# A change to a kernel

A Trainium2 kernel in raw Bass. Each change is traced through the code before it is run; then its result is given, and at the end why.

## The inputs

From the reference program:

~~~python
D_MODEL = 1024
BATCH = 1
SEQ = 512
DEPTH = 1
N_META = 16
HEAD_DIM = 64
SWA_Q_HEADS = D_MODEL // (2 * HEAD_DIM)
SWA_KV_HEADS = max(SWA_Q_HEADS // 4, 1)
SWA_GROUP = SWA_Q_HEADS // SWA_KV_HEADS
FOX_HEADS = D_MODEL // (2 * HEAD_DIM)
SWA_Q_W = SWA_Q_HEADS * HEAD_DIM
SWA_KV_W = SWA_KV_HEADS * HEAD_DIM
FOX_W = FOX_HEADS * HEAD_DIM
D_MIX = SWA_Q_W + FOX_W
OFF_QA = SWA_Q_W
OFF_KA = OFF_QA + SWA_KV_W
OFF_VA = OFF_KA + SWA_KV_W
OFF_QB = OFF_VA + FOX_W
OFF_KB = OFF_QB + FOX_W
OFF_VB = OFF_KB + FOX_W
D_PROJ = OFF_VB + FOX_HEADS
WINDOW = 128
BLOCK = 128
N_BUCKETS = 32
MAX_DISTANCE = 128
D_FF = -(-8 * D_MODEL // (3 * 256)) * 256
EPS = 1e-6
NEG_INF = -1e30
DEPTH_2 = 2
CONF_WIDTH = 512
CONF_KERNEL = 31
SC_WIDTH = 512
SC_KERNEL = 3
MLA_HEADS = 8
QK_NOPE = 64
QK_ROPE = 32
V_HEAD = 64
Q_LORA = 384
KV_LORA = 256
MLA_WIDTH = MLA_HEADS * V_HEAD
ROPE_THETA = 10000.0
Q_BLOCK = 128
N_BRANCH = 3
LN_EPS = 1e-5
RMS_EPS = 1e-6
ADA_SCALE = 0.5
def setup_inputs(seed=0):
    out = dict(first_inputs(seed))
    for name, value in second_inputs(seed + 1).items():
        if name != "x":
            out[name + "_2"] = value
    return out
def setup_inputs(seed=0):
    import zlib
    import numpy as np
    out = dict(_drawn_inputs(seed))
    spreads = {}
    factors = {'sinks': 8.0,
     'b_ada_2': 4.742,
     'conv_a_w_2': 3.335,
     'conv_a_b_2': 8.0,
     'ln_a_g_2': 8.0,
     'ln_a_b_2': 8.0,
     'w_a_out_2': 3.112,
     'q_norm_g_2': 8.0,
     'kv_norm_g_2': 8.0,
     'w_uq_2': 8.0,
     'w_ukv_2': 5.327,
     'w_c_out_2': 5.282}
    for name, (base, spread) in spreads.items():
        noise = np.random.default_rng([zlib.crc32(name.encode()), seed]).standard_normal(out[name].shape)
        drawn = base * np.exp(spread * noise) if base else spread * noise
        out[name] = __import__('jax').numpy.asarray(drawn.astype(out[name].dtype))
    for name, factor in factors.items():
        out[name] = (out[name] * factor).astype(out[name].dtype)
    return out
~~~

## The kernel

This version passes the check below. Parts that the changes do not touch are left out, as marked.

~~~python
import math
from contextlib import ExitStack
import numpy as np
import concourse.bass as bass
from concourse import mybir
ALU = mybir.AluOpType
ACT = mybir.ActivationFunctionType
AX = mybir.AxisListType
F32 = mybir.dt.float32
F32R = mybir.dt.float32r
I32 = mybir.dt.int32
P = 128
T = 512
NM = 16
D = 1024
KD = D // P
DH = 64
HEADS = 8
# ... lines 19 to 26 left out
MLA_SCALE = (64 + 32) ** -0.5
# ... lines 28 to 33 left out
S_IN, S_OUT, S_GU, S_DOWN = 0, 9, 13, 35
# ... lines 35 to 51 left out
class Tally:
    def __init__(self, base=0):
        self.base, self.n = base, 0
    def add(self, k=1):
        self.n += k
    def val(self, extra=0):
        return self.base + (self.n + extra)
# ... lines 59 to 65 left out
    def __init__(self, eng, sem, base=0):
        self.eng, self.sem, self.base, self.n = eng, sem, base, 0
# ... lines 68 to 88 left out
FOX_BATCHES = BATCHES // 2
S_Q2, S_QA, S_OF, S_OW = 6, 7, 9, 11
# ... lines 91 to 96 stand in the diff
    n1 = KD * (Q2_TILES + QA_TILES)
    if i < n1:
        t = i // KD
        return t, i % KD, KD, S_Q2 + t // 2, t % 2
    t = (i - n1) // 4
    return Q2_TILES + QA_TILES + t, (i - n1) % 4, 4, S_OF + t // 4, t % 4
def tiles_ended(j):
    return [dense_step(i)[0] for i in range(dense_until(j - 1), dense_until(j))
            if dense_step(i)[1] == dense_step(i)[2] - 1]
# ... lines 106 to 127 left out
def program(nc, a, out):
    ctx = ExitStack()
    with ctx:
# ... lines 131 to 141 left out
        def sem(name):
            return ctx.enter_context(nc.semaphore(name))
# ... lines 144 to 146 left out
        Xh = sb_at("Xh", [P, KD, T], F32R, o_xh)
# ... lines 148 to 150 left out
        Xl = sb_at("Xl", [P, KD, T], F32R, o_xl)
# ... lines 152 to 160 left out
        vec1 = sb("vec1", [P, 4 * KD])
# ... lines 162 to 172 left out
        Rx = sb_at("Rx", [P, NM + T], F32, o_r - 4 * NM)
# ... lines 174 to 193 left out
        Qb = sb("Qb", [P, HEADS, T])
        Qa = sb("Qa", [P, 4, T])
        o_kb = at[0]
        Kb = sb("Kb", [P, HEADS, NM + T])
# ... lines 198 to 201 left out
        y1 = sb_at("y1", [P, KD, T], F32, o_qb)
# ... lines 203 to 289 left out
        def bank(b, n=T, p0=0, p1=P, c0=0):
            return ps[p0:p1, b * T + c0:b * T + c0 + n]
# ... lines 292 to 302 left out
        first_in = sem("first_in")
        meta_in = sem("meta_in")
# ... lines 305 to 313 stand in the diff
        w_landed = [sem(f"w_landed{i}") for i in range(NBUF)]
        w_hi_done = sem("w_hi_done")
        w_lo_done = sem("w_lo_done")
        tile_full = sem("tile_full")
        slot_done = sem("slot_done")
        bank_read = [sem("bank_read0"), sem("bank_read1")]
# ... lines 320 to 329 left out
        r_copied = sem("r_copied")
# ... lines 331 to 353 left out
        va_copied = sem("va_copied")
# ... lines 355 to 378 left out
        late_y = sem("late_y")
# ... lines 380 to 412 left out
        def _(sp):
# ... lines 414 to 419 left out
            for g in range(1, N_SLOTS):
                if g >= NBUF:
                    sp.wait_ge(slot_done, g - NBUF + 1)
# ... lines 423 to 428 left out
            sp.wait_ge(out_done, 128)
# ... lines 430 to 436 stand in the diff
                nc.gpsimd.memset(pad, 0.0).then_inc(pads_zero, 1)
# ... lines 438 to 464 left out
            nc.gpsimd.memset(Qb[DH:P, :, :], 0.0).then_inc(rows_zero, 1)
# ... lines 466 to 472 left out
            pool.wait_ge(cum_done, 2)
# ... lines 474 to 479 stand in the diff
                pool.dma_start(ada_w[:, t % 2, :], a["w_ada"][t, :, :]).then_inc(adaw_in[t % 2], 16)
# ... lines 481 to 485 left out
            for L in range(LAYERS):
# ... lines 487 to 494 left out
                nc.gpsimd.tensor_copy(K[DH:P, :, :], krope[DH:P, 0:1, :].to_broadcast([DH, HEADS, T])
# ... lines 496 to 510 left out
        def _(pe):
# ... lines 512 to 516 left out
            def mm3(o_, whi, wlo, xhi, xlo, start, stop):
                nc.tensor.matmul(o_, whi, xhi, start=start, stop=False)
                nc.tensor.matmul(o_, whi, xlo, start=False, stop=False)
                return nc.tensor.matmul(o_, wlo, xhi, start=False, stop=stop)
# ... lines 521 to 527 left out
            def pair_tile(g, j, fills, xwait=None, xh=Xh[:, :, :], xl=Xl[:, :, :], lag=0):
# ... lines 529 to 535 left out
            def pair_slot(g, fills, xwait=None):
                split_ready(g)
                for j in range(2):
                    last = pair_tile(g, j, fills, xwait if j == 0 else None)
                    last.then_inc(tile_full if j == 0 else slot_done, 1)
# ... lines 541 to 564 left out
            def bias_row(hd):
                if hd:
                    pe.wait_ge(brow_done, hd)
                else:
                    pe.wait_ge(v_read, 1)
                    pe.wait_ge(tabb_done, 1)
                for o_, c in ((bank(4, ROW_W), slice(0, ROW_W)), (bank(5, ROW_M), slice(ROW_W, ROW))):
                    nc.tensor.matmul(o_, tabb_hi[:, hd, :], onehot_r[:, c], start=True, stop=False)
                    last = nc.tensor.matmul(o_, tabb_lo[:, hd, :], onehot_r[:, c], start=False, stop=True)
                last.then_inc(brow_full, 1)
# ... lines 575 to 578 left out
            def keys_tile(g, j, rows, last_row):
# ... lines 580 to 586 left out
                last.then_inc(tile_full if j == 0 else slot_done, 1)
# ... lines 588 to 601 left out
            for k in range(KD):
                pe.wait_ge(lo_done, k + 1)
                split_ready(0, k // 2)
                for j, half in ((0, 1), (1, 1), (0, 0), (1, 0)):
# ... lines 606 to 608 left out
                    last = mm3(bank(2 * j + half, HALF), whi, wlo, *joined(k, half), k == 0, k == KD - 1)
                    if k == KD - 1 and half == 0:
                        last.then_inc(tile_full if j == 0 else slot_done, 1)
            pe.wait_ge(wf_split, 1)
            for half in range(2):
                for k in range(KD):
                    if half == 0 and k == 4:
                        first_sums()
                    last = mm3(bank(B_O + half, HALF, 0, 8), wf_hi[:, k, :], wf_lo[:, k, :], *joined(k, half),
# ... lines 618 to 623 stand in the diff
            nc.tensor.transpose(bank(5, P, 0, NM), va[:, 0:NM], ident[:, :]).then_inc(va_turned, 1)
            split_ready(1)
# ... lines 626 to 636 left out
            for g in (3, 4):
                split_ready(g)
                for t in range(NB):
                    if g == 3 and t % 2 == 0:
                        pe.wait_ge(bank_read[t // 2], fills.f[t // 2].val())
# ... lines 642 to 647 left out
                    if g == 4:
                        last.then_inc(tile_full, 1)
# ... lines 650 to 656 left out
                last.then_inc(slot_done, 1)
# ... lines 658 to 667 left out
            for j in range(2):
                pe.wait_ge(v_read, 2 + j)
                pair_tile(5, j, fills, None, Xh1[:, :, NM:NM + T], Xl1[:, :, NM:NM + T], 1 - j
                          ).then_inc(tile_full if j == 0 else slot_done, 1)
            def buffer(j, c0, n, p1=P):
                return ps[0:p1, 2 * T * (1 + j % 2) + c0:2 * T * (1 + j % 2) + c0 + n]
            def fox_scores(j):
                hd = batch_head(j)
                for b, n, c0, _ in batch_columns(j):
# ... lines 677 to 680 left out
                    else:
                        last = nc.tensor.matmul(buffer(j, c0, n), q, Kb[:, hd, 0:n], start=True, stop=True)
                return last
            def swa_scores(j):
                i, kv = (j - FOX_BATCHES) // 4, j % 2
                for b, n, c0, _ in batch_columns(j):
                    q = Qa[:, i, b * P:(b + 1) * P]
# ... lines 688 to 694 left out
            def scores(j):
                if j >= 2:
                    pe.wait_ge(pt_done, j - 1)
# ... lines 698 to 708 stand in the diff
                units = batch_columns(j)
                for i, (_, _, _, r0) in enumerate(units):
# ... lines 711 to 717 left out
            def values(j):
# ... lines 719 to 726 left out
                for e in range(2):
                    hd = batch_head(j - 1 + e)
                    cols = slice(P + DH * hd, P + DH * (hd + 1)) if hd < HEADS else slice(DH * e, DH * (e + 1))
                    head = bank(B_O + j // 4 % 2, T, DH * e, DH * (e + 1)).rearrange("p (b q) -> p b q", b=NB)
# ... lines 731 to 735 left out
                while m_ < len(turned):
# ... lines 737 to 740 left out
                    for e, (cols, head, both) in enumerate(heads):
                        last = nc.tensor.matmul(both if n == 2 else head[:, b, :], V[:, k, cols],
# ... lines 743 to 750 stand in the diff
                for i in range(done, until):
                    tile, k, n, g, j = dense_step(i)
# ... lines 753 to 755 left out
                    if g < S_OF:
                        whi, wlo = w(g, k * 2 * P + j * P)
                        xh, xl = Xh1[:, k, NM:NM + T], Xl1[:, k, NM:NM + T]
                    else:
                        if tile == Q2_TILES + QA_TILES:
# ... lines 761 to 763 left out
                    last = mm3(bank(tile % 2), whi, wlo, xh, xl, k == 0, k == n - 1)
                    if k == n - 1:
                        last.then_inc(slot_done if j == (1 if g < S_OF else 3) else tile_full, 1)
                done = until
            def window_step(k, tiles):
                pe.wait_ge(o_lo, 4 + k + 1)
                for j in tiles:
# ... lines 771 to 774 left out
                    if k == 3:
                        last.then_inc(slot_done if j == 3 else tile_full, 1)
# ... lines 777 to 780 left out
            pe.wait_ge(bank_read[0], fills.f[0].val())
# ... lines 782 to 804 left out
            for j in range(4):
                pe.wait_ge(bank_read[j % 2], fills.f[j % 2].val(-1))
# ... lines 807 to 810 left out
                last.then_inc(slot_done if j == 3 else tile_full, 1)
            def two_slots(g, ready, b0, norm=None):
                split_ready(g)
                for k in range(KD):
# ... lines 815 to 817 left out
                    for i in range(4):
# ... lines 819 to 823 left out
                        last = mm3(bank(b0 + i), whi, wlo, Xh[:, k, :], Xl[:, k, :], k == 0, k == KD - 1)
                        if k == KD - 1:
                            last.then_inc(tile_full if i % 2 == 0 else slot_done, 1)
# ... lines 827 to 832 left out
            two_slots(S_GU, KD, 0, norm=2)
            for b in range(2):
                fills.f[b].add(1)
# ... lines 836 to 855 stand in the diff
                def product(kk, j):
                    r = 2 * (q % 2) + kk
                    whi, wlo = w(g, kk * D + j * P)
                    return mm3(bank(j), whi, wlo, act_h[:, r, :], act_l[:, r, :],
                               q == 0 and kk == 0, q == KF // 2 - 1 and kk == 1)
# ... lines 861 to 867 stand in the diff
                    last.then_inc(slot_done, 1)
                else:
                    pe.wait_ge(al_done, 2 * q + 2)
                    for c in range(2):
                        cs = slice(HC * c, HC * (c + 1))
                        for j in range(KD):
# ... lines 874 to 879 left out
                            for kk in range(2):
                                r = 2 * (q % 2) + kk
                                whi, wlo = w(g, kk * D + j * P)
                                last = mm3(bank(j, HC), whi, wlo, act_h[:, r, cs], act_l[:, r, cs],
                                           c == 1 and kk == 0, kk == 1)
                            last.then_inc(slot_done if c == 1 and j == KD - 1 else tile_full, 1)
# ... lines 886 to 948 left out
            for L in range(LAYERS):
# ... lines 950 to 953 left out
                split0 = SP1 - KD + SP2 * L
# ... lines 955 to 962 stand in the diff
                        if c == 0 and k == 4 and L:
# ... lines 964 to 975 left out
                        pe.wait_ge(x_lo, 2 * KD * L + (KD * c + k + 1))
# ... lines 977 to 982 stand in the diff
                            if c == 1 and k == KD - 1:
                                last.then_inc(tile_full if i % 2 == 0 else slot_done, 1)
                split_ready(G + 2)
                for j in range(2):
                    fills.f[j].add(2)
                    for k in range(KD):
                        whi, wlo = w(G + 2, k * 2 * P + j * P)
                        last = mm3(bank(LAT_BANK[4 + j]), whi, wlo, Xh[:, k, :], Xl[:, k, :], k == 0, k == KD - 1)
                    last.then_inc(tile_full if j == 0 else slot_done, 1)
# ... lines 992 to 996 left out
                for s in range(2):
# ... lines 998 to 1001 left out
                    for j in range(4):
# ... lines 1003 to 1006 left out
                        last.then_inc(slot_done if j == 3 else tile_full, 1)
# ... lines 1008 to 1010 left out
                for j in range(4):
# ... lines 1012 to 1015 left out
                    last.then_inc(tile_full, 1)
                for t in range(NB):
# ... lines 1018 to 1022 left out
                    last.then_inc(slot_done if t == NB - 1 else tile_full, 1)
                U0 = NB * HEADS * L
                for b in range(2):
                    pe.wait_ge(bank_read[b], fills.f[b].val(-1))
                pe.wait_ge(kpe_spread, L + 1)
                def half_slot(i, j):
                    if j == 0:
                        split_ready(G + (L_A + i))
                    pair_tile(G + (L_A + i), j, fills).then_inc(tile_full if j == 0 else slot_done, 1)
# ... lines 1032 to 1067 left out
                def y_slot(s, yh, yl, ready, follows=False):
                    split_ready(G + s)
                    for j in range(4):
# ... lines 1071 to 1076 left out
                        last.then_inc(slot_done if j == 3 else tile_full, 1)
# ... lines 1078 to 1089 left out
                for s in range(4):
# ... lines 1091 to 1094 left out
                    for j in range(2):
# ... lines 1096 to 1103 left out
                        last.then_inc(tile_full if j == 0 else slot_done, 1)
                for c in range(2):
                    cs = slice(HC * c, HC * (c + 1))
                    for j in range(2):
# ... lines 1108 to 1120 left out
                        last.then_inc(slot_done if c == 1 and j == 1 else tile_full, 1)
# ... lines 1122 to 1128 left out
        def _(sc):
            def act_(o_, i_, f, **kw):
                return nc.scalar.activation(o_, i_, f, **kw)
            def slot_hi(g, part=None):
                if g >= N_SLOTS:
                    return
                if g:
                    sc.wait_ge(w_landed[g % NBUF], 16 * (g // NBUF + (1 if g % NBUF else 0)))
                else:
                    sc.wait_ge(w0_in[part], 16)
                if g >= NBUF:
                    sc.wait_ge(slot_done, g - NBUF + 1)
                c = slice(0, SLOT) if part is None else slice(part * SLOT // 4, (part + 1) * SLOT // 4)
                last = act_(w_hi[:, g % NBUF, c], w_raw[:, g % NBUF, c], ACT.Copy)
                last.then_inc(w_hi_done, 4 if part is None else 1)
            def square(src, n, k, width=D):
                if not (isinstance(n, int) and n < 2):
                    sc.wait_ge(sq_added, n - 1)
                act_(sq[:, k % 2, :], src, ACT.Square, scale=width ** -0.5).then_inc(sq_ready, 1)
# ... lines 1148 to 1150 left out
            def hi(dst, n, k, src=None):
                sc.wait_ge(t_ready, n + 1)
                act_(dst, tmp[:, k % 2, :] if src is None else src, ACT.Copy).then_inc(hi_done, 1)
            def full(tf, g, last):
                if last:
                    sc.wait_ge(slot_done, g + 1)
                else:
# ... lines 1158 to 1163 stand in the diff
            sc.dma_start(tab[32:33, :], a["outside"]).then_inc(tables_in, 16)
            sc.dma_start(onehot[:, :], a["onehot"]).then_inc(tables_in, 16)
            def bias_row(hd):
                sc.wait_ge(brow_full, hd + 1)
                act_(brow[:, hd, 0:ROW_W], bank(4, ROW_W), ACT.Copy)
                act_(brow[:, hd, ROW_W:ROW], bank(5, ROW_M), ACT.Copy).then_inc(brow_done, 1)
            def token_root(norm, b):
                sc.wait_ge(sum_full, norm + 1)
# ... lines 1172 to 1178 stand in the diff
            def x_square(j):
                act_(y1[:, j, :], h[:, j, :], ACT.Square, scale=D ** -0.5).then_inc(sq_ready, 1)
            for i in range(4):
                gained_hi(2 * i)
                slot_hi(0, i)
                gained_hi(2 * i + 1)
                if i == 0:
                    sc.wait_ge(t_ready, KD)
                    act_(Xh1[:, :, 0:NM], Xf1[:, :, 0:NM], ACT.Copy).then_inc(meta_hi, 1)
                    act_(sqm[:, :, :], metaT[:, :, :], ACT.Square, scale=D ** -0.5).then_inc(meta_sq, 1)
                elif i == 1:
                    sc.wait_ge(wf_in, 16)
                    act_(wf_hi[:, :, :], wf[:, :, :], ACT.Copy).then_inc(wf_ready, 1)
                    x_square(0)
                elif i == 2:
# ... lines 1194 to 1196 left out
            slot_hi(1)
            HALF = (NM + T) // 2
            full(tf, 0, False)
            sc.wait_ge(pads_zero, 5)
            for kv in range(2):
                r = slice(DH * kv, DH * (kv + 1))
                act_(Ka[kv][r, 0:HALF], bank(0, HALF, DH * kv, DH * (kv + 1)), ACT.Copy)
                last = act_(Ka[kv][r, HALF:2 * HALF], bank(1, HALF, DH * kv, DH * (kv + 1)), ACT.Copy)
            last.then_inc(bank_read[0], 1)
            sc.wait_ge(sum_full, 1)
            act_(Rx[:, NM:NM + T], bank(4), ACT.Sqrt, bias=eps[:, 0:1])
            act_(Rx[:, 0:NM], bank(5, NM), ACT.Sqrt, bias=eps[:, 0:1]).then_inc(rt_done, 1)
            full(tf, 0, True)
            act_(va[:, 0:HALF], bank(2, HALF), ACT.Copy).then_inc(bank_read[1], 1)
            act_(va[:, HALF:2 * HALF], bank(3, HALF), ACT.Copy).then_inc(va_copied, 1)
            slot_hi(2)
            sc.wait_ge(logits_full, 1)
# ... lines 1214 to 1219 stand in the diff
            sc.wait_ge(act_own, 1)
# ... lines 1221 to 1227 stand in the diff
                bias_row(hd)
            slot_hi(4)
            slot_hi(5)
            sc.wait_ge(ang_done, 1)
# ... lines 1232 to 1237 stand in the diff
            slot_hi(6)
            slot_hi(7)
            tf.add(1)
            def exps(j):
# ... lines 1242 to 1251 left out
                for i, (_, n, c0, r0) in enumerate(batch_columns(j)):
                    act_(Pr[:, j % 2, r0:r0 + n], ps[:, base + c0:base + c0 + n], ACT.Exp, scale=-1.0,
                         bias=nmax[:, k0 + i:k0 + i + 1], accum_out=rsum[:, k0 + i:k0 + i + 1]).then_inc(exp_done, 1)
            def turned_copy(j):
# ... lines 1256 to 1260 left out
                act_(PT[:, j % 2, 0:n], ps[:, c + 2 * P:c + 2 * P + n], ACT.Copy)
                act_(PTm[0:NM, j % 2, :], ps[0:NM, c:c + 2 * P], ACT.Copy).then_inc(pt_done, 1)
            def out_hi(i):
                sc.wait_ge(pv_done, 2 * (i + 1))
                if i == 4:
# ... lines 1266 to 1277 stand in the diff
            for j in range(BATCHES):
# ... lines 1279 to 1284 left out
                for t in tiles_ended(j):
                    dense_read(t)
                if j in SPLITS:
                    slot_hi(*SPLITS[j])
# ... lines 1289 to 1292 left out
            for s in range(S_OW, S_GU):
# ... lines 1294 to 1311 left out
            act_(R[:, :], bank(B_O), ACT.Copy).then_inc(r_copied, 1)
            sc.wait_ge(c_in, 16)
            act_(cact[:, :], cact[:, :], ACT.Silu).then_inc(cact_done, 1)
            def down_hi(q):
                if q >= 2:
                    sc.wait_ge(slot_done, q + (S_DOWN - 1))
                for kk in range(2):
                    act_(act_h[:, 2 * (q % 2) + kk, :], act[:, 2 * q + kk, :], ACT.Copy).then_inc(ah_done, 1)
            f0, f1 = FILL1[0] - KF, FILL1[1] - KF
            for t in range(KF):
                if t:
                    slot_hi(S_GU + t + 2)
# ... lines 1324 to 1327 left out
                    down_hi(t - (KF - 2))
# ... lines 1329 to 1337 stand in the diff
                if c == 0:
                    full(tf, SLOTS1 - 1, False)
                    src = bank(j, HC)
                else:
                    if j < 2:
                        sc.wait_ge(bank_read[j], FILL1[j])
                    else:
                        sc.wait_ge(late_y, j - 1)
# ... lines 1346 to 1348 left out
                act_(sq[:, j % 2, cs], src, ACT.Square, scale=D ** -0.5).then_inc(sq_ready, 1)
            def down_y(j):
                act_(y[:, j, :], bank(j), ACT.Copy).then_inc(even_y, 1)
# ... lines 1352 to 1389 left out
            for L in range(LAYERS):
# ... lines 1391 to 1399 left out
                for k in range(5):
# ... lines 1401 to 1405 left out
                    act_(lat[:, k, :], bank(LAT_BANK[k]), ACT.Copy).then_inc(bank_read[k % 2], 1)
# ... lines 1407 to 1413 left out
                act_(krope[96:P, 0, :], krope[64:96, 0, :], ACT.Copy).then_inc(kpe_both, 1)
# ... lines 1415 to 1427 left out
                def qk_round(hd):
# ... lines 1429 to 1434 left out
                    act_(Kh[:, :], K[:, hd, :], ACT.Copy).then_inc(qk_hi, 1)
                for j in range(4):
                    full(tf, G + L_UKV, False)
                    for e in range(2):
                        last = act_(K[0:DH, 2 * j + e, :], bank(j, T, DH * e, DH * (e + 1)), ACT.Copy,
                                    scale=-MLA_SCALE)
# ... lines 1441 to 1443 left out
                def a_tile(i, j):
                    if j == 0:
# ... lines 1446 to 1448 left out
                        act_(sig, bank(0), ACT.Sigmoid if i < 4 else ACT.Copy).then_inc(bank_read[0], 1)
                for t in range(NB):
                    full(tf, G + L_UKV, t == NB - 1)
                    act_(Vc[:, t, :], bank(VC_BANK[t]), ACT.Copy).then_inc(bank_read[t % 2], 1)
# ... lines 1453 to 1488 left out
                def scale_h(j):
                    if L == 0:
                        act_(h[:, j, :], h[:, j, :], ACT.Copy, scale=DEEPNORM_ALPHA).then_inc(h_scaled, 1)
# ... lines 1492 to 1530 left out
                for s in range(2):
                    next_hi(L_M + 17 + s)
                    tf.add(3)
                    for j in range(4 * s, 4 * s + 4):
                        sc.wait_ge(t_ready, split0 + (KD + 17 + j + 1))
                        act_(Xh[:, j, :], m[:, j, :], ACT.Copy).then_inc(hi_done, 1)
# ... lines 1537 to 1545 left out
                def half_square(j, c):
# ... lines 1547 to 1549 left out
                    act_(sq[:, j % 2, cs], h[:, j, cs], ACT.Square, scale=D ** -0.5).then_inc(sq_ready, 1)
# ... lines 1551 to 1597 left out
        def _(ve):
# ... lines 1599 to 1604 left out
            def stt(o_, a_, s_, b_, op0, op1):
                return nc.vector.scalar_tensor_tensor(o_, a_, s_, b_, op0, op1)
            def slot_lo(g, part=None):
                if g >= N_SLOTS:
                    return
                ve.wait_ge(w_hi_done, 4 * g + (4 if part is None else part + 1))
                c = slice(0, SLOT) if part is None else slice(part * SLOT // 4, (part + 1) * SLOT // 4)
                last = tt(w_lo[:, g % NBUF, c], w_raw[:, g % NBUF, c], w_hi[:, g % NBUF, c], ALU.subtract)
                last.then_inc(w_lo_done, 4 if part is None else 1)
# ... lines 1614 to 1633 left out
            def full(tf, g, last):
                if last:
                    ve.wait_ge(slot_done, g + 1)
                else:
                    tf.add()
                    ve.wait_ge(tile_full, tf.val())
# ... lines 1640 to 1647 left out
                nc.vector.reciprocal(ri[:, :], rs[:, :]).then_inc(factor_done, 1)
            def gained_rest(j):
# ... lines 1650 to 1656 stand in the diff
            for i in range(4):
                gained_rest(2 * i)
                slot_lo(0, i)
# ... lines 1660 to 1669 left out
            for j in range(1, KD):
                ve.wait_ge(sq_ready, j + 1)
                if j == 1:
                    tt(acc[:, :], y1[:, 0, :], y1[:, 1, :], ALU.add).then_inc(sq_added, 2)
                else:
                    ve.wait_ge(sq_added, j)
                    tt(acc[:, :], acc[:, :], y1[:, j, :], ALU.add).then_inc(sq_added, 1)
            slot_lo(1)
# ... lines 1678 to 1683 stand in the diff
                                               ALU.add, ri1[0:n, t:t + 1]).then_inc(ri_done, 1)
            ve.wait_ge(va_turned, 1)
# ... lines 1686 to 1690 left out
            def keys_read(s, j):
                if j == 0:
                    ve.wait_ge(tile_full, s + 1)
                else:
                    ve.wait_ge(slot_done, s + 1)
                for e in range(2):
                    hd, r = 4 * (s - 1) + 2 * j + e, slice(DH * e, DH * (e + 1))
                    for half in range(2):
                        c = slice(HALF * half, HALF * (half + 1))
                        last = tt(Kb[0:DH, hd, c], bank(2 * j + half, HALF, r.start, r.stop), Rx[r, c], ALU.mult)
                last.then_inc(bank_read[j], 1)
            def queries_read(hd0, b):
                for e in range(2):
                    r = slice(DH * e, DH * (e + 1))
                    last = stt(Qb[0:DH, hd0 + e, :], bank(b, T, r.start, r.stop), -0.125, Rx[r, NM:NM + T],
                               ALU.mult, ALU.mult)
                last.then_inc(bank_read[b], 1)
# ... lines 1708 to 1715 left out
            for kv in range(2):
                r = slice(DH * kv, DH * (kv + 1))
                tt(Ka[kv][r, :], Ka[kv][r, :], Rx[r, :], ALU.mult).then_inc(ka_copied, 1)
            keys_read(1, 0)
# ... lines 1720 to 1732 stand in the diff
            slot_lo(3)
            keys_read(2, 0)
            keys_read(2, 1)
            slot_lo(4)
            slot_lo(5)
# ... lines 1738 to 1744 left out
            for part in (TWO_PI_1, TWO_PI_2, TWO_PI_3):
                own.link(stt(ang, cnt, -part, ang, ALU.mult, ALU.add))
# ... lines 1747 to 1754 left out
            nc.vector.memset(Qb[64:66, :, :], 1.0).then_inc(rows_out, 1)
            for t in range(NB):
                tf.add()
                ve.wait_ge(tile_full, 1 + 3 + t)
# ... lines 1759 to 1761 left out
            nc.vector.memset(rope_q[0:DH, :], 1.0).then_inc(ada_done, 1)
            slot_lo(6)
            ve.wait_ge(tile_full, 8)
            queries_read(0, 0)
# ... lines 1766 to 1783 stand in the diff
                ve.wait_ge(s_full, j + 1)
# ... lines 1785 to 1815 left out
            for j in range(BATCHES):
                normed(j)
                if j + 1 == FOX_BATCHES:
                    ve.wait_ge(bias_in, 64)
# ... lines 1820 to 1827 stand in the diff
                    out_lo(j // 4 - 1)
# ... lines 1829 to 1837 left out
            tf.n = TF1 - (2 * KD - 1) - KF - (S_GU - S_OW) * 3
            for s in range(S_OW, S_GU):
                for j in range(4):
                    full(tf, s, j == 3)
                    n = 4 * (s - S_OW) + j
                    tt(y1[:, n, :], bank(j), y1[:, n, :], ALU.add).then_inc(bank_read[j % 2], 1)
# ... lines 1844 to 1873 left out
            for part in range(2):
                slot_lo(S_GU + 2, part)
            token_roots(2)
            for part in range(2, 4):
                slot_lo(S_GU + 2, part)
            ve.wait_ge(r_copied, 1)
# ... lines 1880 to 1886 left out
            def down_lo(q):
                for kk in range(2):
                    ve.wait_ge(ah_done, 2 * q + kk + 1)
                    r = 2 * (q % 2) + kk
# ... lines 1891 to 1897 stand in the diff
                ve.wait_ge(sgate_done, t + 1)
# ... lines 1899 to 1901 left out
                ve.wait_ge(slot_done, S_GU + t + 1)
                tt(act[:, t, :], sgate[:, t % 2, :], bank(b + 1), ALU.mult).then_inc(bank_read[1], 1)
                if t == 0:
                    ve.wait_ge(cact_done, 1)
# ... lines 1906 to 1914 stand in the diff
            ve.wait_ge(ada_copied, 24 * LAYERS)
# ... lines 1916 to 1926 left out
            def x_rest(n, j, cs):
                ve.wait_ge(x_hi, n + 1)
                tt(Xl[:, j, cs], Xf[:, j, cs], Xh[:, j, cs], ALU.subtract).then_inc(x_lo, 1)
# ... lines 1930 to 1941 left out
            def second_half(j):
                full(tf, SLOTS1 - 1, j == KD - 1)
                if j % 2 == 0:
                    ve.wait_ge(even_y, j // 2 + 1)
                cs = slice(HC, T)
                tt(y[:, j, cs], bank(j, HC), y[:, j, cs], ALU.add).then_inc(bank_read[j] if j < 2 else late_y, 1)
# ... lines 1948 to 1966 left out
            second_half(0)
            second_half(1)
            second_half(2)
            down_add(1, 1)
            slot_lo(SLOTS1 + 1, 0)
            down_roots(0)
            second_half(3)
            slot_lo(SLOTS1 + 1, 1)
            down_x(0, 0)
# ... lines 1976 to 1985 stand in the diff
            second_half(6)
# ... lines 1987 to 1989 left out
            slot_lo(SLOTS1 + 1, 2)
            second_half(7)
# ... lines 1992 to 1996 left out
            slot_lo(SLOTS1 + 1, 3)
# ... lines 1998 to 2009 left out
            for L in range(LAYERS):
# ... lines 2011 to 2023 left out
                ve.wait_ge(slot_done, G + 3)
# ... lines 2025 to 2028 left out
                ve.wait_ge(bank_read[1], bf.f[1].val())
# ... lines 2030 to 2086 left out
                for hd in range(HEADS):
# ... lines 2088 to 2095 left out
                    if hd < 4:
                        tf.add(1)
                        ve.wait_ge(slot_done, G + (L_A + hd + 1))
# ... lines 2099 to 2101 left out
                    else:
                        s = hd - 4
                        tf.add(1)
                        if s == 0:
                            ve.wait_ge(bank_read[1], bf.f[1].val())
# ... lines 2107 to 2109 left out
                        ve.wait_ge(slot_done, G + (L_B + s + 1))
# ... lines 2111 to 2113 left out
                for s in range(4, 8):
# ... lines 2115 to 2118 left out
                    ve.wait_ge(slot_done, G + (L_B + s + 1))
                    i, c, gb = s - 4, btmp[:, 2, :], btmp[:, 3, :]
                    tt(gb, btmp[:, s % 2, :], bank(1), ALU.mult).then_inc(bank_read[1], 1)
                    if i == 0:
                        ve.wait_ge(bank_read[1], bf.f[1].val())
# ... lines 2124 to 2138 left out
                def merge_tiles(s, half, g_, br):
                    sums_at = []
                    for j in range(4):
# ... lines 2142 to 2150 left out
                        else:
                            tt(tmp[:, j % 2, :], g_[:, j, :], bank(j), ALU.mult).then_inc(bank_read[j % 2], 1)
                            ve.wait_ge(bank_read[j % 2], bf.f[j % 2].val())
# ... lines 2154 to 2202 left out
                for s in range(4):
                    next_lo(L_WO + s + 1)
                    for j in range(2):
# ... lines 2206 to 2221 left out
                        if jj == EARLY + 1:
                            for b in range(2):
                                ve.wait_ge(bank_read[b], bf.f[b].val())
# ... lines 2225 to 2476 left out
~~~

## The check

Each version is built for the chip and then run in the instruction-level simulator with its race detector on. The run must end, and the outputs must be finite and agree with the reference within bounds. A version can fail by a data race, a semaphore race, a deadlock, NaN or inf, wrong values, a read of memory that it has not written, or a refusal by the build. The simulator fills memory that was never written with NaN and refuses most reads of bytes that still belong to an earlier tile.

## Change 1, to the kernel above

~~~diff
--- before.py
+++ after.py
@@ -91,6 +91,8 @@
 Q2_TILES, QA_TILES, OF_TILES = 2, 4, 8
 DENSE_STEPS = KD * (Q2_TILES + QA_TILES) + 4 * OF_TILES
 FIRST_STEPS = 7
+GATE_PAIRS = 3
+DOWN_ORDER = (7, 2, 3, 6, 4, 5, 0, 1)
 def dense_until(j):
     return FIRST_STEPS + -(-(j + 1) * (DENSE_STEPS - FIRST_STEPS) // BATCHES)
 def dense_step(i):
@@ -305,9 +307,11 @@
         wf_in = sem("wf_in")
         w0_in = [sem(f"w0_in{i}") for i in range(4)]
         meta_hi = sem("meta_hi")
+        vec1_in = sem("vec1_in")
         meta_lo = sem("meta_lo")
         ri_done = sem("ri_done")
         ka_copied = sem("ka_copied")
+        q_scaled = sem("q_scaled")
         logits_full = sem("logits_full")
         logits_read = sem("logits_read")
         x_in = [sem(f"x_in{i}") for i in range(4)]
@@ -430,7 +434,6 @@
         @block.gpsimd
         def _(pool):
             pool.dma_start(ident[:, :], a["ident"]).then_inc(first_in, 16)
-            pool.dma_start(vec1[:, :], a["vec1"]).then_inc(first_in, 16)
             for i, pad in enumerate((Vm[:, :], PTm[:, :, :], Ka[0][DH:P, :], Ka[1][0:DH, :], Kb[DH:P, :, :])):
                 if i:
                     pool.wait_ge(pads_zero, i)
@@ -474,6 +477,15 @@
             pool.wait_ge(rows_out, 1)
             pool.dma_start(Kb[64:65, :, :], cum[:, :]).then_inc(aug_in, 16)
             pool.dma_start(Qb[65:66, :, :], ncum[:, NM:NM + T]).then_inc(aug_in, 16)
+            for t in range(Q2_TILES + QA_TILES):
+                pool.wait_ge(bank_read[t % 2], 6 - t % 2 + t // 2)
+                if t < Q2_TILES:
+                    for hd in range(4 + 2 * t, 6 + 2 * t):
+                        nc.gpsimd.tensor_tensor(Qb[0:DH, hd, :], Qb[0:DH, hd, :], Rx[0:DH, NM:NM + T], ALU.mult
+                                                ).then_inc(q_scaled, 1)
+                else:
+                    i = t - Q2_TILES
+                    nc.gpsimd.tensor_tensor(Qa[:, i, :], Qa[:, i, :], Rx[:, NM:NM + T], ALU.mult).then_inc(q_scaled, 1)
             pool.wait_ge(slot_done, S_OW + 1)
             pool.dma_start(cact[:, :], a["c"].partition_broadcast(P)).then_inc(c_in, 16)
             def load_ada(t):
@@ -618,6 +630,7 @@
                                k == 0, k == KD - 1)
             last.then_inc(logits_full, 1)
             pe.wait_ge(rt_done, 1)
+            pe.wait_ge(first_in, 16)
             pe.wait_ge(va_copied, 1)
             for t in range(NB):
                 nc.tensor.transpose(bank(4, P, c0=P * t), va[:, NM + t * P:NM + (t + 1) * P], ident[:, :])
@@ -698,11 +711,10 @@
                 if j == 4:
                     pe.wait_ge(bank_read[1], q1_fill)
                 if j == FOX_BATCHES // 2:
-                    for b in range(2):
-                        pe.wait_ge(bank_read[b], q2_fills[b])
+                    pe.wait_ge(q_scaled, 2 * Q2_TILES)
                 if j >= FOX_BATCHES and j % 4 == 0:
                     i = (j - FOX_BATCHES) // 4
-                    pe.wait_ge(bank_read[i % 2], qa_fills[i])
+                    pe.wait_ge(q_scaled, 2 * Q2_TILES + i + 1)
                 (fox_scores if j < FOX_BATCHES else swa_scores)(j).then_inc(s_full, 1)
             def transposes(j):
                 pe.wait_ge(p_done, j + 1)
@@ -743,8 +755,6 @@
                                                 pair(PT[:, e, c]) if n == 2 else PT[:, e, c],
                                                 start=False, stop=m_ == len(turned))
                 last.then_inc(pv_done, 1)
-            q2_fills = [fills.f[b].val(1) for b in range(2)]
-            qa_fills = [fills.f[i % 2].val(2 + i // 2) for i in range(QA_TILES)]
             done = 0
             def dense(until):
                 nonlocal done
@@ -836,20 +846,25 @@
             for g in range(S_GU + 2, S_DOWN):
                 split_ready(g)
                 for j in range(2):
-                    pe.wait_ge(bank_read[j], fills.f[j].val(-1))
+                    if g - S_GU >= GATE_PAIRS:
+                        pe.wait_ge(bank_read[j], fills.f[j].val(1 - GATE_PAIRS))
                     fills.take(j)
                     for k in range(KD):
                         whi, wlo = w(g, k * 2 * P + j * P)
-                        last = mm3(bank(2 * ((g - S_GU) % 2) + j), whi, wlo, Xh[:, k, :], Xl[:, k, :],
+                        last = mm3(bank(2 * ((g - S_GU) % GATE_PAIRS) + j), whi, wlo, Xh[:, k, :], Xl[:, k, :],
                                    k == 0, k == KD - 1)
                     last.then_inc(tile_full if j == 0 else slot_done, 1)
             def down_bank(j):
-                if j in (0, 2):
-                    pe.wait_ge(bank_read[0], fills.f[0].val())
-                if j == 1:
+                if j == 2:
+                    pe.wait_ge(bank_read[0], fills.f[0].val(-2))
+                    pe.wait_ge(bank_read[1], fills.f[1].val(-2))
+                if j == 6:
+                    pe.wait_ge(r_copied, 1)
+                if j == 4:
+                    pe.wait_ge(bank_read[0], fills.f[0].val(-1))
                     pe.wait_ge(bank_read[1], fills.f[1].val(-1))
-                if j in (6, 3):
-                    pe.wait_ge(bank_read[1], fills.f[1].val())
+                if j in (0, 1):
+                    pe.wait_ge(bank_read[j], fills.f[j].val())
             def down_slot(q):
                 g = S_DOWN + q
                 split_ready(g)
@@ -861,7 +876,7 @@
                 if q < KF // 2 - 1:
                     for kk in range(2):
                         pe.wait_ge(al_done, 2 * q + kk + 1)
-                        for j in (4, 5, 7, 0, 1, 2, 6, 3):
+                        for j in DOWN_ORDER:
                             if q == 0 and kk == 0:
                                 down_bank(j)
                             last = product(kk, j)
@@ -955,8 +970,6 @@
                 for b in range(2):
                     fills.take(b)
                 split_ready(G)
-                if L == 0:
-                    pe.wait_ge(late_y, 4)
                 for c in range(2):
                     cs = slice(HC * c, HC * (c + 1))
                     for k in range(KD):
@@ -977,6 +990,8 @@
                         for i in range(4):
                             if c == 0 and i == 2:
                                 split_ready(G + 1, k // 2)
+                            if L == 0 and c == 0 and k == 0:
+                                pe.wait_ge(late_y, i + 1)
                             whi, wlo = w(G + i // 2, k * 2 * P + i % 2 * P)
                             last = mm3(bank(2 + i, HC, c0=HC * c), whi, wlo, Xh[:, k, cs], Xl[:, k, cs],
                                        k == 0, k == KD - 1)
@@ -1158,6 +1173,7 @@
                     tf.add()
                     sc.wait_ge(tile_full, tf.val())
             tf = Tally()
+            sc.dma_start(vec1[:, :], a["vec1"]).then_inc(vec1_in, 16)
             sc.dma_start(metaT[:, :, :], a["metaT"]).then_inc(meta_in, 16)
             sc.dma_start(wf[:, :, :], a["wf"]).then_inc(wf_in, 16)
             sc.dma_start(tab[0:32, :], a["rel_bias"]).then_inc(tables_in, 16)
@@ -1172,7 +1188,7 @@
                 act_(rs[:, :], bank(b, NB), ACT.Sqrt, bias=eps[:, 0:1]).then_inc(rt_done, 1)
             sc.wait_ge(init_done, 1)
             act_(warm[:, :], eps[:, 0:1], ACT.Sqrt)
-            sc.wait_ge(first_in, 32)
+            sc.wait_ge(vec1_in, 16)
             def gained_hi(j):
                 sc.wait_ge(x_in[j // 2], 16)
                 act_(Xh1[:, j, NM:NM + T], h[:, j, :], ACT.Identity, scale=vec1[:, j:j + 1]).then_inc(hi_done, 1)
@@ -1214,6 +1230,7 @@
             act_(cum[:, 0:HALF], bank(B_O, HALF, 0, 8), ACT.Copy)
             act_(cum[:, HALF:2 * HALF], bank(B_ST, HALF, 0, 8), ACT.Copy).then_inc(logits_read, 1)
             bias_row(0)
+            bias_row(1)
             tf.add(2)
             sc.wait_ge(f_biased, 2)
             act_(fa[:, :, :], fx[:, :, :], ACT.Abs).then_inc(act_own, 1)
@@ -1221,7 +1238,6 @@
             act_(fa[:, :, :], fa[:, :, :], ACT.Exp, scale=-1.0).then_inc(act_own, 1)
             sc.wait_ge(act_own, 2)
             act_(fa[:, :, :], fa[:, :, :], ACT.Ln, bias=ones[:, 0:1]).then_inc(f_log, 1)
-            bias_row(1)
             bias_row(2)
             slot_hi(3)
             for hd in range(3, HEADS):
@@ -1232,6 +1248,10 @@
             act_(rope_q[:, :], sq[:, 0, :], ACT.Sin).then_inc(rope_done, 1)
             tf.add(NB)
             sc.wait_ge(slot_done, 5)
+            def queries_read(hd0, b):
+                for e in range(2):
+                    last = act_(Qb[0:DH, hd0 + e, :], bank(b, T, DH * e, DH * (e + 1)), ACT.Copy, scale=-0.125)
+                last.then_inc(bank_read[b], 1)
             sc.wait_ge(ri_done, NB + 1)
             act_(Vm[0:NM, P:P + T], bank(4, T, 0, NM), ACT.Identity, scale=ri1[0:NM, NB:NB + 1]
                  ).then_inc(bank_read[0], 1)
@@ -1266,12 +1286,15 @@
                     sc.wait_ge(slot_done, S_OF)
                 act_(oh[i], bank(B_O + i % 2), ACT.Copy).then_inc(o_hi, 1)
             def dense_read(t):
-                if t < Q2_TILES + QA_TILES:
-                    tf.add(1 if t % 2 == 0 else 0)
-                    return
-                t -= Q2_TILES + QA_TILES
-                full(tf, S_OF + t // 4, t % 4 == 3)
-                act_(y1[:, t, :], bank(t % 2), ACT.Copy).then_inc(bank_read[t % 2], 1)
+                last = t % 2 == 1 if t < Q2_TILES + QA_TILES else (t - Q2_TILES - QA_TILES) % 4 == 3
+                g = S_Q2 + t // 2 if t < Q2_TILES + QA_TILES else S_OF + (t - Q2_TILES - QA_TILES) // 4
+                full(tf, g, last)
+                if t < Q2_TILES:
+                    queries_read(4 + 2 * t, t % 2)
+                elif t < Q2_TILES + QA_TILES:
+                    act_(Qa[:, t - Q2_TILES, :], bank(t % 2), ACT.Copy, scale=-0.125).then_inc(bank_read[t % 2], 1)
+                else:
+                    act_(y1[:, t - Q2_TILES - QA_TILES, :], bank(t % 2), ACT.Copy).then_inc(bank_read[t % 2], 1)
             sc.wait_ge(aug_in, 32)
             act_(warm[:, :], eps[:, 0:1], ACT.Exp)
             exps(0)
@@ -1329,9 +1352,9 @@
             tf.add(KF)
             sc.wait_ge(bank_read[1], FILL1[1] - 1)
             for q in range(1, KF // 2):
-                slot_hi(S_DOWN + q + 1)
                 if q > 1:
                     down_hi(q)
+                slot_hi(S_DOWN + q + 1)
             act_(warm[:, :], eps[:, 0:1], ACT.Sqrt)
             def down_square(j, c):
                 cs = slice(HC * c, HC * (c + 1))
@@ -1650,7 +1673,7 @@
                 ve.wait_ge(hi_done, j + 1)
                 stt(Xl1[:, j, NM:NM + T], h[:, j, :], vec1[:, j:j + 1], Xh1[:, j, NM:NM + T], ALU.mult, ALU.subtract
                     ).then_inc(lo_done, 1)
-            ve.wait_ge(first_in, 32)
+            ve.wait_ge(vec1_in, 16)
             ve.wait_ge(meta_in, 16)
             gains = vec1[:, 0:KD].rearrange("p (k o) -> p k o", o=1).to_broadcast([P, KD, NM])
             tt(Xf1[:, :, 0:NM], metaT[:, :, :], gains, ALU.mult).then_inc(t_ready, KD)
@@ -1678,6 +1701,7 @@
             ve.wait_ge(rt_done, 1)
             nc.vector.reciprocal(Rx[:, :], Rx[:, :]).then_inc(factor_done, 1)
             ve.wait_ge(factor_done, 1)
+            ve.wait_ge(first_in, 16)
             for t in range(NB + 1):
                 n, c0 = (P, NM + t * P) if t < NB else (NM, 0)
                 nc.vector.tensor_tensor_reduce(sq[0:n, t // NB, t % NB * P:t % NB * P + n], Rx[0:n, c0:c0 + n], ident[0:n, 0:n], 1.0, 0.0, ALU.mult,
@@ -1720,13 +1744,13 @@
             ve.wait_ge(consts_in, 16 * N_CONST)
             ts(nsink[:, :], sinkb[:, :], -1.0, None, ALU.mult).then_inc(nsink_done, 1)
             slot_lo(2)
-            nc.vector.memset(Kb[64:66, :, :], 1.0)
             ve.wait_ge(f_full, 1)
             for t in range(NB):
                 last = stt(fx[:, t, :], bank(B_O, 8, c0=32 + 8 * t), ri1[:, t:t + 1], bfb[:, :], ALU.mult, ALU.add)
             last.then_inc(f_biased, 1)
             stt(fx[0:NM, NB, :], bank(B_O, 8, 0, NM, c0=32 + 8 * NB), ri1[0:NM, NB:NB + 1], bfb[0:NM, :],
                 ALU.mult, ALU.add).then_inc(f_biased, 1)
+            nc.vector.memset(Kb[64:66, :, :], 1.0)
             ve.wait_ge(f_log, 1)
             stt(ls[:, :, :], fx[:, :, :], 0.0, fa[:, :, :], ALU.min, ALU.subtract).then_inc(ls_done, 1)
             keys_read(1, 1)
@@ -1766,18 +1790,6 @@
             slot_lo(7)
             ve.wait_ge(slot_done, 6)
             queries_read(2, 1)
-            def dense_read(t):
-                if t >= Q2_TILES + QA_TILES:
-                    return
-                if t % 2 == 0:
-                    ve.wait_ge(tile_full, 9 + t // 2)
-                else:
-                    ve.wait_ge(slot_done, S_Q2 + t // 2 + 1)
-                if t < Q2_TILES:
-                    queries_read(4 + 2 * t, t % 2)
-                else:
-                    stt(Qa[:, t - Q2_TILES, :], bank(t % 2), -0.125, Rx[:, NM:NM + T], ALU.mult, ALU.mult
-                        ).then_inc(bank_read[t % 2], 1)
             def maxima(j):
                 k0 = 2 * (j % 2)
                 base = 2 * T * (1 + j % 2)
@@ -1820,8 +1832,6 @@
                     ve.wait_ge(nsink_done, 1)
                 if j + 1 < BATCHES:
                     maxima(j + 1)
-                for t in tiles_ended(j):
-                    dense_read(t)
                 if j - 1 in SPLITS:
                     slot_lo(*SPLITS[j - 1])
                 if j % 4 == 1 and j > 4:
@@ -1891,7 +1901,7 @@
                     tt(act_l[:, r, :], act[:, 2 * q + kk, :], act_h[:, r, :], ALU.subtract).then_inc(al_done, 1)
             for t in range(KF):
                 full(tf, S_GU + t, False)
-                b = 2 * (t % 2)
+                b = 2 * (t % GATE_PAIRS)
                 tt(tmp[:, t % 2, :], bank(b), R[:, :], ALU.mult).then_inc(bank_read[0], 1)
                 if t:
                     slot_lo(S_GU + t + 2)
@@ -1906,9 +1916,9 @@
                 for c in (2 * t, 2 * t + 1):
                     ada_column(c, c // 2, c % 2, ada_prod[:, :])
             for q in range(1, KF // 2):
-                slot_lo(S_DOWN + q + 1)
                 if q > 1:
                     down_lo(q)
+                slot_lo(S_DOWN + q + 1)
                 if 2 <= q < 6:
                     c = 2 * KF + q - 2
                     ada_column(c, c // 2, c % 2, sgate[:, :, :].rearrange("p a n -> p (a n)"))
@@ -1976,10 +1986,10 @@
             down_x(1, 0)
             second_half(4)
             down_rest(0, 0)
+            second_half(5)
             down_add(2, 1)
             down_x(2, 0)
             down_rest(1, 0)
-            second_half(5)
             down_add(3, 1)
             down_x(3, 0)
             down_rest(2, 0)
~~~

### Trace

1. Hunks in order.
 - Constants `GATE_PAIRS = 3` and `DOWN_ORDER`.
 - New semaphores `vec1_in`, `q_scaled`.
 - The `vec1` load leaves the Pool queue and `first_in`; it goes to the ACT queue with `vec1_in`.
 - Pool gains six waits on `bank_read` and eight in-place multiplies (`Qb` heads 4-7, `Qa` 0-3) by `Rx`.
 - PE waits `first_in` 16 before the `va` transposes.
 - `scores` waits `q_scaled`; `q2_fills` and `qa_fills` go.
 - The gate loop rotates three bank pairs; `down_bank` waits and order change.
 - The `late_y` wait is split per bank.
 - ACT: `bias_row(1)` earlier; `queries_read` and a real `dense_read`; `down_hi` before `slot_hi`.
 - Vector: `vec1_in` and `first_in` waits, Kb memset later, `dense_read` gone, `b = 2 * (t % GATE_PAIRS)`, `down_lo` before `slot_lo`, `second_half(5)` earlier.

2. `vec1` and `ident`. `first_in` now receives 16, from `ident` alone. Both printed waits for 32 became `vec1_in, 16`. Does a reader of `ident` lose its order? Vector gets `ve.wait_ge(first_in, 16)` before the reduce that reads `ident`, and PE gets one before the first printed transpose. Later users on those engines follow those waits. Each semaphore has one DMA, so 16 means all landed, as the Trainium skill's DMA page states. This closes.

3. `bank_read` counts that the Pool needs.
 - Bank 0: ACT Ka copy 1, `keys_read(1, 0)` 2, `keys_read(2, 0)` 3, ACT `Vm[0:NM...]` 4, `queries_read(0, 0)` 5. Tile 0 makes 6, tile 2 makes 7, tile 4 makes 8.
 - Bank 1: `va` 1, `keys_read(1, 1)` 2, `keys_read(2, 1)` 3, `queries_read(2, 1)` 4. Tile 1 makes 5, tile 3 makes 6, tile 5 makes 7.
 - The formula `6 - t % 2 + t // 2` gives 6, 5, 7, 6, 8, 7 for t = 0..5. It agrees with the printed increments. The Vector V-tile reads (lines 1759-1761) are left out, but PE guards the next use of those banks with `v_read`.

4. Can a Pool wait be met by a different increment? The fifth on bank 0 is Vector's, the sixth ACT's. ACT's read follows `tile_full` of tile 0, which PE writes into bank 0 after Vector's read of that bank; the PE wait at lines 753-755 is left out and that part was not changed. Later increments in the attention part are all ACT's, in order. No alternative increment appears.

5. ACT's tile count. `tf` runs 1 (slot 0), +2 = 3, +NB = 7, +1 = 8. Tile 0 calls `full(tf, 6, False)`, giving 9, the value that the old Vector wait `9 + t // 2` used. Tile 1 waits `slot_done` 7. Tiles 2 and 4 give 10 and 11; tiles 3 and 5 wait slots 8 and 9. The old `tf.add(1 if t % 2 == 0 else 0)` added the same total, so the OF tiles keep their counts.

6. When do tiles end? `dense_until(j)` = 7 + ceil(73(j+1)/32), taking 32 batches (16 window batches in `swa_scores`, doubled). The range for j = 0 is 7..9, which holds step 7: tile 0. Tile 1 (step 15) ends at j = 3, tile 2 (23) at 7, tile 3 (31) at 10, tile 4 (39) at 14, tile 5 (47) at 17. `scores(8)` needs `q_scaled` 4, from tiles 0 and 1. `scores(16)`, 20, 24 and 28 need 5, 6, 7, 8, from tiles 2, 3, 4, 5. Each tile ends well before.

7. Could ACT's new wait in `dense_read` block a slot split that the same tile needs? ACT now waits at j before `slot_hi(*SPLITS[j])`, with the hi parts of SPLITS up to j-1 done. The old Vector code waited at the same j with only the lo parts of SPLITS up to j-2 done, and that ran. No cycle comes from the splits.

8. The Pool operands. `Qb[0:DH, hd, :]`, `Qa` and `Rx` are SBUF fp32, so the no-PSUM rule for GpSimd holds. Each multiply is in place on the same partitions, so no Q7 core reads another core's partitions. `Rx` was made by Vector's reciprocal, and the `bank_read` chain passes through Vector's key reads that use it. Is `Rx` overwritten too soon, since `R` lies over it? The last wait, `q_scaled` 4 + 3 + 1 = 8 at `scores(28)`, puts every Pool read before PE's later work and so before ACT's `R` copy. `y1` lies over `Qb`, but its first tile ends at step 51 (j = 19), after `scores(15)`. ACT writes the bytes under the same views before Pool reads them. The Pool waits ahead of the loop (`cum_done`, `rows_out`) do not depend on `q_scaled`. Closed by `pe.wait_ge(q_scaled, 2 * Q2_TILES + i + 1)`.

9. `queries_read` on ACT moves PSUM partitions 64-127 to SBUF 0-63; the unchanged ACT write `K[0:DH, 2 * j + e, :]` has that form too. ACT is strict FIFO, so the increment on the second activation covers both heads.

10. Gate loop. `two_slots` fills banks 0-3 for t = 0, 1. t = 2 goes to banks 4, 5 with no wait; t = 3 to 0, 1 with `val(-2)`, reads through t = 0; t = 21 to 0, 1 after t = 18 was read. Vector reads 2 * (t % 3) and the next: 0, 2, 4, 0. Who last read banks 4, 5? Bank 4: attention batch 31 (odd buffer), whose `pt_done` precedes PE's values; bank 5: Vector's `h` update after that, which precedes the `lo_done` counts that PE awaits in `two_slots`. The old `down_bank` also let 4 and 5 go with no wait of their own, which rests on PE order. Bank 6 (`B_O`) holds the broadcast for `R` and is outside the rotation.

11. Down banks. The last gate pairs are t = 19 in 2, 3; t = 20 in 4, 5; t = 21 in 0, 1. Order 7, 2, 3, 6, 4, 5, 0, 1: at 2, both semaphores at `val(-2)` cover t = 19; at 6, `r_copied` covers the reader of `B_O`; at 4, `val(-1)` covers t = 20; at 0 and 1, `val()` covers t = 21. All eight are in the order once. Bank 7 keeps no wait in `down_bank`, as before; its sums must be read before PE can broadcast the root. This closes.

12. Split order. `down_hi(2)` waits `slot_done` 36, slot 35, whose weights were split by `slot_hi(S_GU + t + 2)` (t = 21 reaches S_DOWN + 1). For q = 10, slot S_DOWN + 8 must end; it was split at iteration 7. Vector keeps the same ascending order. No cycle.

13. `late_y`. `second_half(2..5)` make it 1..4; bank 2 + i needs i + 1. PE at k = 0 needs `x_lo` 1 from `down_rest(0, 0)`, after `second_half(4)`; i = 3 needs `second_half(5)`, which is the next call. `second_half(5)` needs only a down tile and keeps j ascending for `tf`. No cycle.

14. `bias_row(1)` on ACT now precedes `f_biased` and `f_log`. Does PE's `bias_row(1)` come before anything that needs `f_log`, such as a tile waiting for `keys_read(1, 1)`? PE's call order (lines 626-636) is left out. PE's `bias_row(1)` itself waits only `brow_done` 1, and Vector reaches `f_full` without ACT beyond `slot_hi(2)`. A cycle is neither shown nor excluded.

15. The Kb memset moves later but stays ahead of `rows_out`, which Pool awaits before its DMA into `Kb[64:65]`. Nothing printed between reads those rows.

16. Weighing. Every printed count agrees. The riskiest new access is the Pool's in-place scaling, closed by the `bank_read` values 6, 5, 7, 6, 8, 7 and the `q_scaled` waits. The one open point is a possible deadlock at `bias_row(1)`. The forecast is a pass.

Verdict before the run: it passes the check (chance of passing: 80 in 100).

### Result

The version passed the check.

## Why change 1 passed

A near version failed with a data race:

~~~text
RaceCondition: Single-core race (core 0)
READ(ident_59) without proper synchronization with prior op WRITE(ident_59) that updates first_in to 16, but this READ only waited on first_in >= 0. The prior op is SDMA packets on SWDGE queue 0 (qPoolDynamic) engines 0,1,2,3,4,5,6,7,8,9,10,11,12,13,14,15 (#0 on engine 0).
Prior Instruction I-458 :  PL DMACopy out=[dt.float32@ident_59_set:[[128, 128], [1, 128]]] in=[dt.float32@in_ident_set:[[128, 128], [1, 128]]] queue=qPoolDynamic mode=Copy oob_is_err=True cce_op=AluOpType.bypass single_packet=False ant_dge_precooked=False  update:S[first_in]+=16
[cut]
~~~

From that version to this one:

~~~diff
--- before.py
+++ after.py
@@ -631,4 +631,5 @@
             last.then_inc(logits_full, 1)
             pe.wait_ge(rt_done, 1)
+            pe.wait_ge(first_in, 16)
             pe.wait_ge(va_copied, 1)
             for t in range(NB):
~~~

It could most easily have broken at `ident`. In the old kernel the ACT and Vector engines waited `first_in, 32` before their first reads of `vec1`. PE's first weight product waits `lo_done`, which Vector raises after that wait, so PE already had `ident` in order without a wait of its own.

The change moves `vec1` to `vec1_in`, and that indirect cover goes with it. Before the `va` transposes PE waits `rt_done` and `va_copied`, both raised by ACT, which no longer waits for `first_in` in any printed line. Vector's new `ve.wait_ge(first_in, 16)` does not help: neither semaphore is Vector's. `pe.wait_ge(first_in, 16)` keeps the read right.

The near version lacks just that line. Its message names the write, Pool's `ident` DMA updating `first_in` to 16, and a READ that "only waited on first_in >= 0". The reader is not named in the part shown; it is likely a transpose `nc.tensor.transpose(bank(4, P, c0=P * t), ...)`, since only PE's wait differs.

The rule, from the message and the DMA page of the Trainium skill: no value below the full 16 shows that the data has landed; an engine that has observed the full 16, directly or through a chain of semaphores, may read it. Whether the DMA would lose that race on a chip: not run.

The trace in hindsight. The forecast was right. Step 2 decided it: it noticed that `first_in` now comes from `ident` alone and closed PE's read with "PE gets one before the first printed transpose", the line the near version lacks. It did not say why PE needs its own wait: `rt_done` and `va_copied` come from ACT.

The counts hold: 6, 5, 7, 6, 8, 7 on `bank_read`, 73 steps over 32 batches, and `late_y` 1 to 4. Step 16 ranks the Pool scaling as riskiest; the near run points to `ident`.

Steps 3, 4, 10, 11 and 14 rest partly on left-out lines. The pass settles step 14's open deadlock at `bias_row(1)` for the simulator.

To carry over. When a load is moved off a semaphore that it shared with another load, list every engine that reads the load left behind and check that each still observes its full count, directly or through a semaphore raised after such a wait.
